# A change to a kernel

A Trainium2 kernel in Tile. Each change is traced through the code before it is run; then its result is given, and at the end why.

## The inputs

From the reference program:

~~~python
D_MODEL = 1024
BATCH = 1
SEQ = 256
DEPTH = 1
ATTN_HEADS = 8
HEAD_DIM = 64
ATTN_WIDTH = ATTN_HEADS * HEAD_DIM
CONV_GROUPS = 8
CONV_CH = D_MODEL - ATTN_WIDTH
MIX_WIDTH = ATTN_WIDTH + CONV_CH
IN_COLS = 3 * ATTN_WIDTH + 2 * CONV_CH
CONV_KERNEL = 31
MOBA_BLOCK = 256
MOBA_TOPK = 3
Q_CHUNK = 128
NUM_BUCKETS = 32
MAX_DISTANCE = 128
D_FF = -(-8 * D_MODEL // (3 * 256)) * 256
RMS_EPS = 1e-6
LN_EPS = 1e-5
NEG_INF = -1e30
ATTN_SCALE = HEAD_DIM ** -0.5
kernel_name = 'hymba_moba_conformer_block'
_drawn_inputs = setup_inputs
def setup_inputs(seed: int = 0) -> dict:
    key = jax.random.key(seed)
    ks = jax.random.split(key, 16)
    f32 = jnp.float32
    nrm = lambda k, shape, scale: jax.random.normal(k, shape, f32) * scale
    return {
        'x': jax.random.normal(ks[0], (BATCH, SEQ, D_MODEL), f32),
        'mix_norm_g': 1.0 + nrm(ks[1], (DEPTH, D_MODEL), 0.02),
        'w_in': nrm(ks[2], (DEPTH, D_MODEL, IN_COLS), D_MODEL ** -0.5),
        'rel_bias': nrm(ks[3], (NUM_BUCKETS, ATTN_HEADS), 0.5),
        'conv_w': nrm(ks[4], (DEPTH, CONV_KERNEL, CONV_CH), CONV_KERNEL ** -0.5),
        'conv_b': nrm(ks[5], (DEPTH, CONV_CH), 0.02),
        'conv_ln_g': 1.0 + nrm(ks[6], (DEPTH, CONV_CH), 0.02),
        'conv_ln_b': nrm(ks[7], (DEPTH, CONV_CH), 0.02),
        'w_out': nrm(ks[8], (DEPTH, MIX_WIDTH, D_MODEL), MIX_WIDTH ** -0.5),
        'ffn_norm_g': 1.0 + nrm(ks[9], (DEPTH, D_MODEL), 0.02),
        'w_gate': nrm(ks[10], (DEPTH, D_MODEL, D_FF), D_MODEL ** -0.5),
        'w_up': nrm(ks[11], (DEPTH, D_MODEL, D_FF), D_MODEL ** -0.5),
        'w_down': nrm(ks[12], (DEPTH, D_FF, D_MODEL), D_FF ** -0.5),
        'final_norm_g': 1.0 + nrm(ks[13], (D_MODEL,), 0.02),
    }
def setup_inputs(seed=0):
    import zlib
    import numpy as np
    out = dict(_drawn_inputs(seed))
    spreads = {}
    factors = {'mix_norm_g': 4.926,
     'conv_b': 9.284,
     'conv_ln_g': 16.941,
     'conv_ln_b': 17.611,
     'ffn_norm_g': 4.177,
     'final_norm_g': 7.515}
    for name, (base, spread) in spreads.items():
        noise = np.random.default_rng([zlib.crc32(name.encode()), seed]).standard_normal(out[name].shape)
        drawn = base * np.exp(spread * noise) if base else spread * noise
        out[name] = __import__('jax').numpy.asarray(drawn.astype(out[name].dtype))
    for name, factor in factors.items():
        out[name] = (out[name] * factor).astype(out[name].dtype)
    return out
~~~

## The kernel

This version passes the check below.

~~~python
import math
from contextlib import ExitStack
import numpy as np
import concourse.bass as bass
import concourse.tile as tile
from concourse import mybir
from concourse._compat import with_exitstack
F32 = mybir.dt.float32
F32R = mybir.dt.float32r
AF = mybir.ActivationFunctionType
ALU = mybir.AluOpType
P = 128
S = 256
D = 1024
KD = D // P
H = 8
HD = 64
NB = 32
TAPS = 31
CC = 4
FF = 2816
NF = FF // P
FG = NF // 2
RMS_EPS = 1e-6
LN_EPS = 1e-5
MASK = 1e30
ZN = 384
HW = 1024
Q = 5
ONV = TAPS - 4 * Q
UW = S + 32
LOOK = 2
FINE = ("a0_0", "a0_4", "a1_0")
COPY_V = (("a0_0", 0), ("a0_0", 1))
WARM = 9
SHIFT = 16
MIX = 48
PROGRAM = """
ld.a1_0 a0.0 a0.1 a0.2 a0.3 pl ld.a1_1 a0.4 a0.5 a0.6 hb pz a0.7 ld.qk0
w.a1_0.0 w.a1_0.1 zs zd sq.0 sq.1 w.a1_0.2 cw.0.1 w.a1_0.3 sq.2 sq.3 sq.4 ld.qk1 a1.0 w.a1_1.0 sq.5 sq.6 sq.7 h.a1_1.1 h.qk0.0 h.qk0.1 a1.1 cw.0.0 rs rd
w.a1_1.1 w.qk0.0 bd ld.qk2 a1.2 rb glu.0 ud.0 w.qk0.1 ld.v0 us.0 a1.3 w.qk1.0 w.qk1.1 ca.0 glu.1 ud.1 ld.qk3 us.1
qk.0.0 qk.0.1 qo.0 h.qk2.0 h.qk2.1 ca.1 w.qk2.0 w.qk2.1 ct.0.1.3 qk.1.0 ct.0.3.4 ld.v1 qk.1.1 qo.1 h.v0.0 h.v0.1 ct.0.4.6 qk.2.0 sc.0 sc.1 t.0 t.1
c.0.0 ct.0.6.7 h.qk3.0 w.v0.0 n.0 n.1 c.0.1 w.v0.1 h.qk3.1 w.qk3.0 ct.0.7.8 ct.0.8.10 qk.2.1 qo.2 ld.o0 fl.0 fo.0 fl.1 fo.1 w.qk3.1 h.v1.0 ct.0.10.11 co.0 w.v1.0
v.0 ld.o1 qk.3.0 h.v1.1 w.v1.1 h.o0.0 ct.1.1.3 qk.3.1 qo.3 h.o0.1 w.o0.0 cw.1.0 cw.1.1 ct.1.3.5 v.1 sc.2 sc.3 t.2 t.3 ld.o2
c.1.0 ct.1.5.7 n.2 n.3 c.1.1 ct.1.7.9 ct.1.9.11 h.o1.0 co.1 l.1 v.2 v.3 fl.2 fl.3 vt w.o0.1 fo.2 fo.3 l.2 ld.o3 w.o1.0
pv.0 mo.0 pv.1 mo.1 l.6 pv.2 mo.2 pv.3 mo.3 l.3 w.o1.1 ld.g0 w.o2.0 w.o2.1 ld.u0 o.0 o.1 l.7 w.o3.0 o.2 h.o3.1 ld.g1 l.4 l.5 w.o3.1 w.g0.0 o.3 w.g0.1 o.4
f.0 f.1 g.0 f.2 g.1 f.3 g.2 f.4 g.3 f.5 g.4 f.6 g.5 f.7 g.6 g.7 w.u0.0 ld.u1 w.u0.1 ld.g2 hs.0 hs.1 hs.2 hs.3 hs.4 hs.5 hs.6 hs.7 w.g1.0 w.g1.1
"""
PV_G1, PV_G2, PV_CB, PV_LG, PV_LB, PV_T = 0, 8, 16, 20, 24, 28
PV_CW = PV_T + CC * ONV
PV_FOLD = PV_CW + 16 * Q
PV_N = PV_FOLD + 32
@with_exitstack
def block_kernel(ctx, tc, xT, w_in, w_out, w_gu, w_down, pvec, gfin, relb, hot, out):
    nc = tc.nc
    const = ctx.enter_context(tc.tile_pool(name="const", bufs=1))
    wts = ctx.enter_context(tc.tile_pool(name="wts", bufs=9))
    psum = ctx.enter_context(tc.tile_pool(name="psum", bufs=1, space=bass.MemoryType.PSUM))
    dram = ctx.enter_context(tc.tile_pool(name="dram", bufs=1, space=bass.MemoryType.DRAM))
    ph1 = ExitStack()
    w1 = ph1.enter_context(tc.tile_pool(name="w1", bufs=1))
    def mm(*args, **kw):
        return tc.keep_in_program_order(nc.tensor.matmul(*args, **kw))
    def turn(o, i):
        return tc.keep_in_program_order(nc.tensor.transpose(o, i, ident))
    class InOrder:
        def __init__(self, engine):
            self.engine = engine
        def __getattr__(self, name):
            f = getattr(self.engine, name)
            return lambda *a, **k: tc.keep_in_program_order(f(*a, **k))
    act, vec, pool, sync = (InOrder(e) for e in (nc.scalar, nc.vector, nc.gpsimd, nc.sync))
    def bank(i, name):
        return psum.tile([P, 512], F32, tag=f"b{i}", name=name)
    steps = [t.split(".") for t in PROGRAM.split()]
    places = {f"a1_{i}": (w_in, 4096 + 2048 * i) for i in range(2)}
    places.update({f"qk{i}": (w_in, 8192 + 2048 * i) for i in range(4)})
    places.update({f"v{i}": (w_in, 16384 + 2048 * i) for i in range(2)})
    places.update({f"o{i}": (w_out, 2048 * i) for i in range(4)})
    order = [(*places[t[1]], t[1]) for t in steps if t[0] == "ld" and t[1] in places]
    for g in range(FG + 2):
        if g < FG:
            order += [(w_gu, 4096 * g, f"g{g}"), (w_gu, 4096 * g + 2048, f"u{g}")]
        if g > 1:
            order += [(w_down, 2048 * (g - 2), f"d{g - 2}")]
    order.reverse()
    raws, parts = {}, {}
    low = wts.tile([P, 9 * HW + 128], F32R, name="wl", bufs=1)
    slot = iter(range(1000))
    def pieces(name):
        n = HW // 2 if name in FINE else HW
        return [(i, slice(j, j + n)) for i in range(2) for j in range(0, HW, n)]
    def load(src, lo, name):
        raws[name] = [wts.tile([P, HW], F32, tag="raw", name=f"raw_{name}_{i}", bufs=6) for i in range(2)]
        for i, c in pieces(name):
            n = c.stop - c.start
            sync.dma_start(raws[name][i][:, c], bass.AP(
                tensor=src.tensor, offset=src.offset + (lo + i * HW + c.start) * P, ap=[[n, P], [1, n]]))
            yield
    def fetch(name):
        assert order[-1][2] == name, name
        for _ in load(*order.pop()):
            pass
    def take(name):
        if name[0] in "gud" and name not in ("g0", "u0", "g1"):
            while order and len(raws) < 1 + LOOK:
                fetch(order[-1][2])
        return raws.pop(name)
    upper = {}
    def high(name, i):
        if i == 0:
            raw = take(name)
            upper[name] = []
            parts[name] = []
            for n in range(2):
                wh = wts.tile([P, HW], F32R, tag="wh", name=f"wh_{name}_{n}")
                lo = next(slot) % 9 * HW + (128 if name[0] in "gud" else 32)
                wl = low[:, lo : lo + HW]
                parts[name].append((wh, wl))
                upper[name] += [(raw[n], wh, wl, c) for m, c in pieces(name) if m == n]
        raw, wh, wl, c = upper[name][i]
        if (name, i) in COPY_V:
            vec.tensor_copy(wh[:, c], raw[:, c])
        else:
            act.copy(wh[:, c], raw[:, c])
        made.add((name, i))
    made = set()
    def split(name, i=None):
        for n in range(len(pieces(name))) if i is None else (i,):
            if (name, n) not in made:
                high(name, n)
            raw, wh, wl, c = upper[name][n]
            vec.tensor_sub(wl[:, c], raw[:, c], wh[:, c].bitcast(F32))
    def cut(name, c, n):
        return [w[:, c % HW : c % HW + n] for w in parts[name][c // HW]]
    def in_turns(w):
        return w.rearrange("p (h a) -> p a h", h=2)
    def mm3(o, name, c, uh, ul, start, stop):
        wh, wl = cut(name, c, P)
        mm(o, wh, uh, start=start, stop=False, skip_group_check=True)
        mm(o, wh, ul, start=False, stop=False, skip_group_check=True)
        return mm(o, wl, uh, start=False, stop=stop, skip_group_check=True)
    xs = const.tile([P, KD, S], F32, name="xs")
    us = const.tile([P, KD * 2 * S + SHIFT], F32R, name="us")
    u_x, u_h = (us[:, i : i + KD * 2 * S].rearrange("p (k n s) -> p k n s", k=KD, n=2) for i in (0, SHIFT))
    uh, ul = u_x[:, :, 0], u_x[:, :, 1]
    hh, hl = u_h[:, :, 0], u_h[:, :, 1]
    pv = const.tile([P, PV_N + 8], F32, name="pv")
    mhalf = const.tile([P, 8], F32, name="mhalf")
    ones = const.tile([P, P], F32, name="ones")
    ident = const.tile([P, P], F32, name="ident")
    warm = const.tile([P, 1], F32, name="warm")
    accx = w1.tile([P, S], F32, name="accx")
    rbt = w1.tile([2 * NB, 24], F32, name="rbt")
    rbr = w1.tile([2 * NB, H], F32R, name="rbr")
    hot_s = w1.tile([2 * NB, S], F32, name="hot_s", tag="lg", bufs=2)
    upad = [w1.tile([P, 2 * UW + 4], F32, name=f"upad{i}", tag="pts", bufs=4) for i in range(2)]
    ustk = []
    wstk = [w1.tile([P, 8 * Q, 32], F32, name=f"wstk{i}", tag="wstk", bufs=2) for i in range(2)]
    invc = w1.tile([P, P], F32, name="invc")
    vec.memset(warm, 0.0)
    act.dma_start(pv[:, 0:PV_T], pvec[:, 0:PV_T])
    act.activation(warm, warm, AF.Sigmoid)
    first = [load(w_in, 2048 * i, f"a0_{4 * i}") for i in range(2)]
    for k in range(KD):
        next(first[k // 4])
        sync.dma_start(xs[:, k], xT[k])
    sync.dma_start(hot_s, hot)
    sync.dma_start(rbt[:, 0:H], bass.AP(tensor=relb.tensor, offset=relb.offset, ap=[[0, 2], [H, NB], [1, H]]))
    pool.memset(ones, 1.0)
    wm = bank(4, "wm")
    for i in range(WARM):
        mm(wm[:, 0:P], ones, ones, start=i == 0, stop=i == WARM - 1)
    pool.memset(ident, 0.0)
    pool.affine_select(out=ident, in_=ident, compare_op=ALU.not_equal, fill=1.0, base=0,
                       pattern=[[-1, P]], channel_multiplier=1)
    pool.memset(mhalf, -0.5)
    for t in upad:
        pool.memset(t[:, 0 : TAPS - 1], 0.0)
        pool.memset(t[:, TAPS - 1 + S : UW + TAPS - 1], 0.0)
        pool.memset(t[:, UW + TAPS - 1 + S :], 0.0)
    pool.memset(invc, 1.0 / (CC * P))
    zs = w1.tile([H, ZN], F32, name="zs", tag="lg", bufs=2)
    pool.memset(zs, -MASK)
    def late_columns():
        sync.dma_start(pv[:, PV_T:PV_N], pvec[:, PV_T:])
    col = lambda lo, i: pv[:, lo + i : lo + i + 1]
    def conv_weights(half, j):
        n = 4 * Q
        fold, cw = pv[:, PV_FOLD:PV_N], pv[:, PV_CW + (2 * half + j) * n :]
        vec.tensor_tensor(
            wstk[half][:, j * n : j * n + n],
            bass.AP(tensor=fold.tensor, offset=fold.offset, ap=[fold.ap[0], [0, n], [1, 32]]),
            bass.AP(tensor=cw.tensor, offset=cw.offset, ap=[cw.ap[0], [1, n], [0, 32]]), op=ALU.mult)
    def rstd(acc, n, eps, name, b):
        ps = bank(b, f"ps_{name}")
        for t in range(2):
            mm(ps[:, t : t + 1], acc[:, t * P : (t + 1) * P], ones[:, 0:1], start=True, stop=True)
        ms = const.tile([P, 2], F32, name=f"ms_{name}")
        vec.tensor_scalar(ms, ps[:, 0:2], 1.0 / n, eps, op0=ALU.mult, op1=ALU.add)
        rc = const.tile([P, 2], F32, name=f"rc_{name}")
        pool.tensor_tensor(rc, ms, mhalf[:, 0:2], op=ALU.pow)
        return rc
    def diagonal(rc, name):
        dg = const.tile([P, S], F32, name=f"dg_{name}", tag="dg")
        for t in range(2):
            vec.tensor_scalar(dg[:, t * P : (t + 1) * P], ident, rc[:, t : t + 1], None, op0=ALU.mult)
        return dg
    def wide(dg, name, b):
        pb = bank(b, f"pb_{name}")
        mm(pb[:, :S], ones, dg, start=True, stop=True)
        return pb
    def sumsq(a, src, k, n):
        if k == 0:
            act.activation(a, src, AF.Square)
        else:
            sq = const.tile([P, S], F32, name=f"sq_{n}{k}", tag="sq", bufs=3)
            act.activation(sq, src, AF.Square)
            vec.tensor_add(a, a, sq)
    def upper_u(k, g):
        act.activation((hh if g == PV_G2 else uh)[:, k], xs[:, k], AF.Copy, scale=col(g, k))
    def lower_u(k, g):
        u, v = (hh, hl) if g == PV_G2 else (uh, ul)
        vec.scalar_tensor_tensor(v[:, k], xs[:, k], col(g, k), u[:, k].bitcast(F32), op0=ALU.mult, op1=ALU.subtract)
    cacc = w1.tile([P, CC, S], F32, name="cacc")
    csq = []
    cv = lambda c: cacc[:, c]
    cw = lambda c: csq[0][:, c]
    def conv_tap(c, n):
        u = upad[c // 2][:, c % 2 * UW + 4 * Q + n : c % 2 * UW + 4 * Q + n + S]
        w = col(PV_T, n * CC + c)
        if n == 0:
            act.activation(cv(c), u, AF.Identity, scale=w, bias=col(PV_CB, c))
        else:
            vec.scalar_tensor_tensor(cv(c), u, w, cv(c), op0=ALU.mult, op1=ALU.add)
    def conv_taps(half, lo, hi):
        for n in range(lo, hi):
            for j in range(2):
                conv_tap(2 * half + j, n)
    ud = [dram.tile([P, 2 * UW + 4], F32, name=f"ud{half}") for half in range(2)]
    def stack_out(half):
        pool.dma_start(ud[half], upad[half])
    def stack_in(half):
        row = 2 * UW + 4
        ustk.append(w1.tile([P, 4, 2 * UW], F32, name=f"ustk{half}", tag="stk", bufs=2))
        for r in range(4):
            sync.dma_start(ustk[half][32 * r : 32 * r + 32], bass.AP(
                tensor=ud[half].tensor, offset=ud[half].offset + r, ap=[[row, 32], [32 * row, 4], [1, 2 * UW]]))
    pc = {}
    def conv(half, j):
        if j == 0:
            pc[half] = bank(2 + half, f"pc{half}")
        for q in range(Q):
            for g in range(4):
                mm(pc[half][32 * g : 32 * g + 32, j * S : (j + 1) * S], wstk[half][:, (4 * j + g) * Q + q],
                   ustk[half][:, g, j * UW + 4 * q : j * UW + 4 * q + S],
                   start=j == 0 and q == 0, stop=q == Q - 1, skip_group_check=True)
    def conv_out(half):
        for j in range(2):
            c = 2 * half + j
            vec.tensor_add(cv(c), pc[half][:, j * S : (j + 1) * S], cv(c))
        vec.tensor_add(s4[:, half], cv(2 * half), cv(2 * half + 1))
    pa, pg = [], []
    def a_mm(half, k, name, c):
        late = half == 0 and k < 2
        for n, j in [(n, j) for n in range(3) for j in range(4)] if late else [(n, j) for j in range(4) for n in range(3)]:
            o = (pa if j < 2 else pg)[half][:, (j % 2) * S : (j % 2 + 1) * S]
            w, u = cut(name, c + j * P, P)[n == 2], (ul if n == 1 else uh)[:, k]
            mm(o, w, u, start=k == 0 and n == 0 and j % 2 == 0, stop=k == KD - 1 and n == 2, skip_group_check=True)
    def glu(half):
        t = [w1.tile([P, 2, S], F32, name=f"gl{2 * half + j}", tag="q", bufs=4) for j in range(2)]
        part = lambda p, j: p[half][:, j * S : (j + 1) * S]
        pad = lambda j: upad[half][:, j * UW + TAPS - 1 : j * UW + TAPS - 1 + S]
        for j in range(2):
            vec.tensor_mul(t[j][:, 0], part(pg, j), rb)
            act.activation(t[j][:, 0], t[j][:, 0], AF.Sigmoid)
        for j in range(2):
            vec.tensor_mul(t[j][:, 1], part(pa, j), rb)
            vec.tensor_mul(pad(j), t[j][:, 1], t[j][:, 0])
        if half == 1:
            act.activation(warm, t[1][:, 0, 0:1], AF.Exp)
    for half in range(2):
        pa.append(bank(2 * half, f"pa{half}"))
        pg.append(bank(2 * half + 1, f"pg{half}"))
    xn = {}
    def scale_x():
        xn["c"] = rstd(accx, D, RMS_EPS, "x", 5)
    def scale_diagonal():
        xn["d"] = diagonal(xn["c"], "x")
    rb = w1.tile([P, S], F32, name="rb")
    def row_scale():
        pb = wide(xn["d"], "x", 7)
        act.copy(rb, pb[:, :S])
    zd = dram.tile([H, ZN], F32, name="zd")
    bias = w1.tile([P, H, S], F32, name="bias")
    def a1(i):
        for k in range(2 * i, 2 * i + 2):
            a_mm(1, k, f"a1_{i // 2}", k % 4 * 512)
    pzs = []
    def bias_parts():
        pzs.append(const.tile([2 * NB, S], F32R, name="hot_r", tag="sq", bufs=3))
        vec.tensor_copy(pzs[0], hot_s)
        vec.tensor_copy(rbr, rbt[:, 0:H])
        low = slice(NB, 2 * NB)
        vec.tensor_sub(rbr[low], rbt[low, 0:H], rbr[low].bitcast(F32))
    def bias_mm():
        pzs.append(bank(6, "pz"))
        mm(pzs[1][0:H, 0:S], rbr, pzs[0], start=True, stop=True)
    def bias_copy():
        vec.tensor_copy(zs[:, P - 1 : P - 1 + S], pzs[1][0:H, 0:S])
    def bias_out():
        pool.dma_start(zd, zs)
    def bias_in():
        sync.dma_start(bias, bass.AP(tensor=zd.tensor, offset=zd.offset, ap=[[1, P], [ZN, H], [1, S]]))
    mix = []
    vt = w1.tile([P, 2, 512], F32, name="vt")
    pts = {}
    sm = w1.tile([P, 4, 2, 2], F32, name="sm")
    rs = w1.tile([P, 4, 2, 2], F32, name="rs")
    pqk, qs, ks, pss, prb, pst = {}, {}, {}, {}, {}, {}
    TILES = ((0, slice(0, P), slice(0, P)), (1, slice(P, 3 * P), slice(0, 2 * P)))
    def qk_mm(hp, j):
        if j == 0:
            pqk[hp] = bank(4 + hp % 2, f"pqk{hp}")
        for k in range(KD):
            mm3(pqk[hp][:, j * S : (j + 1) * S], f"qk{hp}", k * S + j * P, uh[:, k], ul[:, k], k == 0, k == KD - 1)
    def qk_out(hp):
        qk = w1.tile([P, 2, S], F32, name=f"qk{hp}", tag="q", bufs=4)
        two = bass.AP(tensor=rb.tensor, offset=rb.offset, ap=[rb.ap[0], [0, 2], rb.ap[1]])
        vec.tensor_mul(qk, pqk[hp].rearrange("p (j s) -> p j s", j=2), two)
        qs[hp], ks[hp] = qk[:, 0], qk[:, 1]
    def score(hp):
        for e in range(2):
            pss[hp, e] = bank(((6, 7), (0, 1), (4, 6), (7, 5))[hp][e], f"ps{hp}{e}")
        for t, cols, keys in TILES:
            for e in range(2):
                r = slice(e * HD, (e + 1) * HD)
                mm(pss[hp, e][:, cols], qs[hp][r, t * P : (t + 1) * P], ks[hp][r, keys], start=True, stop=True)
    def logits(hp):
        for e in range(2):
            h, ps = 2 * hp + e, pss[hp, e]
            lg = w1.tile([P, 3 * P], F32, name=f"lg{h}", tag="lg", bufs=2)
            mn = w1.tile([P, 2], F32, name=f"mn{h}", tag="mn", bufs=4)
            for t, cols, bc in TILES:
                vec.tensor_tensor_reduce(
                    out=lg[:, cols], in0=ps[:, cols], in1=bias[:, h, bc][:, ::-1], scale=-(HD ** -0.5), scalar=3e38,
                    op0=ALU.add, op1=ALU.min, accum_out=mn[:, t : t + 1])
            pr = prb[hp, e] = w1.tile([P, 3 * P], F32, name=f"p{h}", tag="p", bufs=4)
            for t, cols, bc in TILES:
                act.activation(pr[:, cols], lg[:, cols], AF.Exp, bias=mn[:, t : t + 1], scale=-1.0,
                               accum_out=sm[:, hp, e, t : t + 1])
    def normed(hp):
        for e in range(2):
            vec.reciprocal(rs[:, hp, e], sm[:, hp, e])
            for t, cols, bc in TILES:
                p = prb[hp, e][:, cols]
                act.activation(p, p, AF.Copy, scale=rs[:, hp, e, t : t + 1])
    def flip(hp):
        for e in range(2):
            pt = pst[hp, e] = bank(((6, 7), (3, 5), (4, 6), (7, 5))[hp][e], f"pt{hp}{e}")
            for i in range(3):
                turn(pt[:, i * P : (i + 1) * P], prb[hp, e][:, i * P : (i + 1) * P])
    def flip_out(hp):
        pts[hp] = w1.tile([P, 2, 3 * P], F32, name=f"pts{hp}", tag="pts", bufs=4)
        for e in range(2):
            act.copy(pts[hp][:, e], pst[hp, e][:, 0 : 3 * P])
    pvt = []
    def v_mm(i):
        if i == 0:
            pvt.extend(bank(t, f"pv{t}") for t in range(2))
        for k in range(2 * i, 2 * i + 2):
            wh, wl = map(in_turns, cut(f"v{k // 4}", (k % 4) * 512, 512))
            for t in range(2):
                tok = slice(t * P, (t + 1) * P)
                mm(pvt[t], uh[:, k, tok], wh, start=k == 0, stop=False)
                mm(pvt[t], uh[:, k, tok], wl, start=False, stop=False)
                mm(pvt[t], ul[:, k, tok], wh, start=False, stop=k == KD - 1)
    def v_out():
        for t in range(2):
            if t == 0:
                act.activation(vt[:, t], pvt[t], AF.Copy, scale=xn["c"][:, t : t + 1])
            else:
                vec.tensor_scalar(vt[:, t], pvt[t], xn["c"][:, t : t + 1], None, op0=ALU.mult)
    po = {}
    def pv_mm(hp):
        po[hp] = bank(4 + hp, f"po{hp}")
        for t, q, p in ((0, slice(0, S), slice(0, 2 * P)), (1, slice(P, S), slice(2 * P, 3 * P))):
            for e in range(2):
                h = 2 * hp + e
                mm(po[hp][e * HD : (e + 1) * HD, q], vt[:, t, h * HD : (h + 1) * HD], pts[hp][:, e, p],
                   start=t == 0, stop=t == 1, skip_group_check=True)
    def mix_out(hp):
        if not mix:
            mix.extend(w1.tile([P, KD * S + MIX], F32R, name=n, tag="stk", bufs=2)[:, MIX:].rearrange("p (k s) -> p k s", k=KD)
                       for n in ("mh", "ml"))
        mh, ml = mix
        act.copy(mh[:, hp], po[hp][:, 0:S])
        if hp == 3:
            act.activation(warm, sm[:, 3, 1, 1:2], AF.Silu)
        vec.tensor_sub(ml[:, hp], po[hp][:, 0:S], mh[:, hp].bitcast(F32))
    def o_part(o, k, m, start=False, stop=False):
        c = (k % 2) * D + m * P
        mm3(o, f"o{k // 2}", c, mix[0][:, k], mix[1][:, k], start, stop)
    py, done = [], []
    def o_mm(k):
        if not done:
            py.extend(bank(i, f"py{i}") for i in range(4))
        for m in range(KD):
            o_part(py[m % 4][:, (m // 4) * S : (m // 4 + 1) * S], k, m, not done and m < 4)
        done.append(k)
    s4 = w1.tile([P, 2, S], F32, name="s4")
    ln = {}
    def norm(part):
        if part == 1:
            vec.tensor_add(s4[:, 0], s4[:, 0], s4[:, 1])
        elif part == 2:
            pm = bank(2, "pm")
            mm(pm[:, :S], invc, s4[:, 0], start=True, stop=True)
            for c in range(CC):
                vec.tensor_sub(cv(c), cv(c), pm[:, :S])
        elif part == 6:
            csq.append(w1.tile([P, CC, S], F32, name="csq", tag="wstk", bufs=2))
            for c in range(CC):
                act.activation(cw(c), cv(c), AF.Square)
        elif part == 3:
            vec.tensor_add(s4[:, 0], cw(0), cw(1))
            vec.tensor_add(s4[:, 1], cw(2), cw(3))
            vec.tensor_add(s4[:, 0], s4[:, 0], s4[:, 1])
        elif part == 7:
            ln["dg"] = diagonal(rstd(s4[:, 0], CC * P, LN_EPS, "ln", 4), "ln")
        elif part == 4:
            ln["r"] = wide(ln["dg"], "ln", 5)
        else:
            for c in range(CC):
                vec.tensor_mul(cv(c), cv(c), ln["r"][:, :S])
                act.activation(cw(c), cv(c), AF.Silu, scale=col(PV_LG, c), bias=col(PV_LB, c))
                act.copy(mix[0][:, 4 + c], cw(c))
            for c in range(CC):
                vec.tensor_sub(mix[1][:, 4 + c], cw(c), mix[0][:, 4 + c].bitcast(F32))
    acch = const.tile([P, S], F32, name="acch")
    def finish(m):
        assert len(done) == KD - 3
        rest = [k for k in range(KD) if k not in done]
        o = py[m % 4][:, (m // 4) * S : (m // 4 + 1) * S]
        for k in rest:
            o_part(o, k, m, stop=k == rest[-1])
        vec.tensor_add(xs[:, m], o, xs[:, m])
        upper_u(m, PV_G2)
    def a0(k):
        high(f"a0_{k // 4 * 4}", k % 4)
        upper_u(k, PV_G1)
        lower_u(k, PV_G1)
        split(f"a0_{k // 4 * 4}", k % 4)
        a_mm(0, k, f"a0_{k // 4 * 4}", k % 4 * 512)
    ops = {"ld": fetch, "zd": bias_out, "bd": bias_in, "ud": stack_out, "us": stack_in, "h": high, "w": split, "rb": row_scale, "hb": bias_parts, "pl": late_columns, "pz": bias_mm, "zs": bias_copy, "vt": v_out, "rs": scale_x, "rd": scale_diagonal, "ca": lambda half: conv_taps(half, 0, 1),
           "a0": a0, "a1": a1, "glu": glu, "qk": qk_mm, "qo": qk_out, "sc": score, "t": logits, "n": normed, "fl": flip,
           "fo": flip_out, "v": v_mm, "pv": pv_mm, "mo": mix_out, "l": norm, "o": o_mm, "f": finish, "c": conv,
           "co": conv_out, "cw": conv_weights, "ct": conv_taps, "hs": lambda m: sumsq(acch, xs[:, m], m, "h"),
           "sq": lambda k: sumsq(accx, xs[:, k], k, "x"), "g": lambda m: lower_u(m, PV_G2)}
    for op, *args in steps:
        ops[op](*(int(a) if a.isdigit() else a for a in args))
    ph1.close()
    spare = iter((4, 5, 6) + 200 * (7, 6, 4, 5))
    w2 = ctx.enter_context(tc.tile_pool(name="w2", bufs=1))
    gf = w2.tile([P, D], F32, name="gf")
    pd = [[bank(2 * t + n, f"pd{t}{n}") for n in range(2)] for t in range(2)]
    pf, ff, acts = {}, {}, {}
    def up_mm(g, t, k):
        wh, wl = map(in_turns, cut("gu"[k // 4] + str(g), k % 4 * 512, 512))
        tok = slice(t * P, (t + 1) * P)
        mm(pf[g][t], hh[:, k, tok], wh, start=k == 0, stop=False)
        mm(pf[g][t], hh[:, k, tok], wl, start=False, stop=False)
        mm(pf[g][t], hl[:, k, tok], wh, start=False, stop=k == KD - 1)
    def gate_up(g):
        pf[g] = [bank(next(spare), f"pf{g}{t}") for t in range(2)]
        for k in range(KD):
            for t in range(2):
                up_mm(g, t, k)
    def swiglu(g):
        for t in range(2):
            sg = w2.tile([P, S], F32, name=f"fs{g}{t}", tag="fs", bufs=2)
            act.activation(sg, pf[g][t][:, 0:S], AF.Silu, scale=rc2[:, t : t + 1])
            ff[g, t] = w2.tile([P, S], F32, name=f"ff{g}{t}", tag="ff", bufs=4)
            vec.tensor_mul(ff[g, t], sg, pf[g][t][:, S : 2 * S])
    fd = [dram.tile([4, 2, P, 2 * 32], F32, name=f"fd{n}") for n in range(3)]
    fb = {}
    def send(g):
        fv = w2.tile([P, 4, 2, 2 * 32], F32, name=f"fv{g}", tag="fv", bufs=2)
        for t in range(2):
            vec.transpose(fv[:, :, t], ff[g, t])
        d = fd[g % 3]
        pool.dma_start(d.rearrange("b t p c -> p (b t) c"), fv.rearrange("p b t c -> p (b t) c"))
        fb[g] = w2.tile([P, 2, 4, 2, 32], F32, name=f"fb{g}", tag="fb", bufs=3)
        for b in range(4):
            pool.dma_start(fb[g][32 * b : 32 * b + 32].rearrange("p t a i s -> p (t a) (i s)"),
                           d[b].rearrange("t (a j) c -> j (t a) c", a=4))
    def parts_of(g):
        if g not in acts:
            acts[g] = [w2.tile([P, 2, 2, P], F32R, name=f"{n}{g}", tag=n, bufs=3) for n in ("fh", "fl")]
        return acts[g]
    def land(g):
        for t in range(2):
            fh, fl = (a[:, t].rearrange("p i (a s) -> p i a s", a=4) for a in parts_of(g))
            f = fb[g][:, t].rearrange("p a i s -> p i a s")
            act.copy(fh, f)
            vec.tensor_sub(fl, f, fh.bitcast(F32))
    def flip_ff(g, t):
        pt = bank(next(spare), f"pt{g}{t}")
        for i in range(2):
            turn(pt[:, i * P : (i + 1) * P], ff[g, t][:, i * P : (i + 1) * P])
        fh, fl = (a[:, t].rearrange("p i s -> p (i s)") for a in parts_of(g))
        act.copy(fh, pt[:, 0:S])
        vec.tensor_sub(fl, pt[:, 0:S], fh.bitcast(F32))
    def down(g, i, t, lo, hi, o=None, start=None, stop=None):
        f = 2 * g + i
        a, b = lo % 512 // 2, (lo % 512 + hi - lo) // 2
        wh, wl = (in_turns(w)[:, a:b] for w in cut(f"d{g}", i * D + lo // 512 * 512, 512))
        fh, fl = (a[:, t, i] for a in acts[g])
        if o is None:
            o = pd[t][lo // 512][:, lo % 512 : lo % 512 + hi - lo]
            start, stop = f == 0, f == (NF - 1 if lo == 0 else NF - 3)
        mm(o, fh, wh, start=start, stop=False, skip_group_check=True)
        mm(o, fh, wl, start=False, stop=False, skip_group_check=True)
        mm(o, fl, wh, start=False, stop=stop, skip_group_check=True)
    ht = w2.tile([P, 2, D], F32, name="ht")
    hb = w2.tile([P, KD, KD, 32], F32, name="hb")
    hd = dram.tile([S, D], F32, name="hd")
    def h_turn(m):
        tc.keep_in_program_order(vec.transpose(hb[:, :, m], xs[:, m].rearrange("p (b j) -> p b j", j=32)))
    def h_rows():
        for a in range(4):
            tc.keep_in_program_order(pool.dma_start(bass.AP(tensor=hd.tensor, offset=hd.offset + a * S, ap=[[D, 32], [32 * D, KD], [1, S]]),
                           hb[32 * a : 32 * a + 32].rearrange("p b m j -> p b (m j)")))
        for t in range(2):
            pool.dma_start(ht[:, t], hd[t * P : (t + 1) * P, :])
    pf[0] = [bank(next(spare), f"pf0{t}") for t in range(2)]
    for k in range(KD):
        for t in range(2):
            up_mm(0, t, k)
        if k == 5:
            rc2 = rstd(acch, D, RMS_EPS, "h", next(spare))
            split("u1")
    nc.sync.dma_start(gf, bass.AP(tensor=gfin.tensor, offset=gfin.offset, ap=[[0, P], [1, D]]))
    for g in range(FG):
        swiglu(g)
        if g < FG - 1:
            send(g)
            gate_up(g + 1)
        if g > 0:
            split(f"d{g - 1}")
            land(g - 1)
        if 0 < g < FG - 2:
            for i in range(2):
                for t in range(2):
                    for n in range(2):
                        down(g - 1, i, t, n * 512, n * 512 + 512)
        if g < FG - 2:
            split(f"g{g + 2}")
            split(f"u{g + 2}")
        if 1 <= g <= 4:
            h_turn(2 * g - 2)
            h_turn(2 * g - 1)
        if g == 4:
            h_rows()
    split(f"d{FG - 1}")
    for i in range(2):
        for t in range(2):
            for n in range(2):
                down(FG - 3, i, t, n * 512, n * 512 + 512)
        flip_ff(FG - 1, i)
    def last(g, t, lo, hi, *o):
        for i in range(2):
            down(g, i, t, lo, hi, *((o[0], i == 0, i == 1) if o else ()))
    a, b = FG - 2, FG - 1
    for t in range(2):
        rows = slice(t * P, (t + 1) * P)
        ss = w2.tile([P, 3], F32, name=f"ss{t}")
        hg = w2.tile([P, D], F32, name=f"hg{t}", tag="hg", bufs=2)
        def add_rows(src, lo, hi):
            hv = ht[:, t, lo:hi]
            vec.scalar_tensor_tensor(hv, src, rc2[:, t : t + 1], hv, op0=ALU.mult, op1=ALU.add)
        def square_rows(i, lo, hi):
            sq = w2.tile([P, 512], F32, name=f"fsq{t}{i}", tag="fsq", bufs=2)
            act.activation(sq[:, : hi - lo], ht[:, t, lo:hi], AF.Square, accum_out=ss[:, i : i + 1])
        def gain_rows(lo, hi):
            vec.tensor_mul(hg[:, lo:hi], ht[:, t, lo:hi], gf[:, lo:hi])
        last(a, t, 0, 512)
        last(b, t, 0, 512)
        add_rows(pd[t][0], 0, 512)
        square_rows(0, 0, 512)
        gain_rows(0, 512)
        last(a, t, 512, 1024)
        add_rows(pd[t][1], 512, 1024)
        ms = w2.tile([P, 2], F32, name=f"fms{t}")
        for n, (lo, hi) in enumerate(((512, 768), (768, 1024))):
            pe = bank(next(spare), f"pe{t}{n}")[:, 0 : hi - lo]
            last(b, t, lo, hi, pe)
            if n == 1:
                vec.tensor_scalar(ms[:, 0:1], ss[:, 0:1], 1.0 / D, RMS_EPS, op0=ALU.mult, op1=ALU.add)
            add_rows(pe, lo, hi)
            if n == 0:
                square_rows(1, lo, hi)
        vec.scalar_tensor_tensor(ms[:, 0:1], ss[:, 1:2], 1.0 / D, ms[:, 0:1], op0=ALU.mult, op1=ALU.add)
        sq = w2.tile([P, 512], F32, name=f"fsq{t}2", tag="fsq", bufs=2)
        vec.tensor_tensor_reduce(out=sq[:, 0:S], in0=ht[:, t, 768:1024], in1=ht[:, t, 768:1024], scale=1.0 / D, scalar=ms[:, 0:1],
                                 op0=ALU.mult, op1=ALU.add, accum_out=ms[:, 1:2])
        gain_rows(512, 768)
        rf = w2.tile([P, 1], F32, name=f"rf{t}")
        pool.tensor_tensor(rf, ms[:, 1:2], mhalf[:, 0:1], op=ALU.pow)
        act.activation(hg[:, 0:512], hg[:, 0:512], AF.Copy, scale=rf)
        act.dma_start(out[rows, 0:512], hg[:, 0:512])
        vec.tensor_scalar(hg[:, 512:768], hg[:, 512:768], rf, None, op0=ALU.mult)
        sync.dma_start(out[rows, 512:768], hg[:, 512:768])
        vec.scalar_tensor_tensor(hg[:, 768:1024], ht[:, t, 768:1024], rf, gf[:, 768:1024], op0=ALU.mult, op1=ALU.mult)
        sync.dma_start(out[rows, 768:1024], hg[:, 768:1024])
def _buckets():
    half = NB // 2
    d = np.arange(S)
    large = half + (np.log(np.maximum(d, 1) / half) / math.log(128 / half) * (NB - half) + 1e-9).astype(int)
    return np.where(d < half, d, np.minimum(large, NB - 1))
def _one_hot():
    hot = np.zeros((2, NB, S), np.float32)
    hot[:, _buckets(), np.arange(S)] = float(HD) ** 0.5
    return hot.reshape(2 * NB, S)
def _conv_taps(w):
    return w[: 4 * Q].reshape(Q, 4, 16, 32).transpose(1, 3, 2, 0).reshape(P, 16 * Q)
def _pieces(w, fine=0):
    j = [*range(0, fine, HW // 2), *range(fine, w.shape[1] + 1, HW)]
    return np.concatenate([w[:, a:b].ravel() for a, b in zip(j, j[1:])])
def _rows(w):
    k = w.shape[0] // P
    return w.reshape(k, P, w.shape[1]).transpose(1, 0, 2)
def _rows_d(w):
    return w.reshape(4, KD, 32, w.shape[1]).transpose(0, 2, 1, 3).reshape(P, KD, w.shape[1])
def _in_turns(w):
    return w.reshape(*w.shape[:-1], -1, S, 2).swapaxes(-1, -2).reshape(w.shape)
def _turned(w):
    g = w[: FF - S].reshape(FG - 1, 4, 2, 32, D).transpose(0, 2, 1, 3, 4).reshape(FF - S, D)
    return np.concatenate([g, w[FF - S :]], axis=0)
def _layout(x, mix_norm_g, w_in, rel_bias, conv_w, conv_b, conv_ln_g, conv_ln_b, w_out,
            ffn_norm_g, w_gate, w_up, w_down, final_norm_g):
    flat = lambda a: np.ascontiguousarray(a.reshape(P, -1))
    wi = _rows_d(w_in[0])
    q, k, v, a, g = (wi[:, :, i * 512 : (i + 1) * 512] for i in range(5))
    parts = []
    for half in range(2):
        c = slice(half * S, (half + 1) * S)
        parts.append(np.concatenate([a[:, :, c], g[:, :, c]], axis=2).reshape(P, -1))
    for hp in range(4):
        c = slice(hp * P, (hp + 1) * P)
        parts.append(np.concatenate([q[:, :, c], k[:, :, c]], axis=2).reshape(P, -1))
    parts.append(_in_turns(v).reshape(P, -1))
    pairs = [_rows_d(w[0]).reshape(P, KD, FG, S).transpose(0, 2, 1, 3) for w in (w_gate, w_up)]
    cols = lambda b: b.reshape(-1, P).T
    pvec = np.concatenate(
        [_rows_d(mix_norm_g[0][:, None])[:, :, 0], _rows_d(ffn_norm_g[0][:, None])[:, :, 0], cols(conv_b[0]), cols(conv_ln_g[0]), cols(conv_ln_b[0]),
         *(cols(w) for w in conv_w[0][4 * Q :]), _conv_taps(conv_w[0]), np.tile(np.eye(32, dtype=np.float32), (4, 1))], axis=1)
    return {
        "xT": np.ascontiguousarray(_rows_d(np.ascontiguousarray(x[0].T)).transpose(1, 0, 2)),
        "w_in": _pieces(np.concatenate(parts, axis=1), 2048 * len(FINE)),
        "w_out": _pieces(flat(_rows(w_out[0].reshape(D, 4, KD, 32).transpose(0, 2, 1, 3).reshape(D, D)))),
        "w_gu": _pieces(flat(_in_turns(np.concatenate(pairs, axis=3)))),
        "w_down": _pieces(flat(_rows(_turned(_in_turns(w_down[0]))))),
        "pvec": np.ascontiguousarray(pvec),
        "gfin": np.ascontiguousarray(final_norm_g),
        "relb": np.ascontiguousarray(rel_bias),
        "hot": _one_hot(),
    }
def kernel(**inputs):
    import concourse.bacc as bacc
    from concourse.bass_utils import run_bass_kernel_spmd
    arrays = _layout(**{k: np.asarray(v) for k, v in inputs.items()})
    nc = bacc.Bacc("TRN2", target_bir_lowering=False, num_devices=1)
    aps = [
        nc.dram_tensor(f"in_{n}", a.shape, mybir.dt.from_np(a.dtype), kind="ExternalInput").ap()
        for n, a in arrays.items()
    ]
    out = nc.dram_tensor("out_0", (S, D), F32, kind="ExternalOutput").ap()
    with tile.TileContext(nc) as tc:
        block_kernel(tc, *aps, out)
    r = run_bass_kernel_spmd(nc, [{f"in_{n}": a for n, a in arrays.items()}], core_ids=[0])
    return r.results[0]["out_0"].reshape(1, S, D)
~~~

## The check

Each version is built for the chip and then run in the instruction-level simulator with its race detector on. The run must end, and the outputs must be finite and agree with the reference within bounds. A version can fail by a data race, a semaphore race, a deadlock, NaN or inf, wrong values, a read of memory that it has not written, or a refusal by the build. The simulator fills memory that was never written with NaN and refuses most reads of bytes that still belong to an earlier tile. Tile gives a tile its slot at its first write; tiles of one tag take their slots in the order in which the code first writes them, while other ready work may be reordered; a deadlock over slots is found when the kernel is built.

## Change 1, to the kernel above

~~~diff
--- before.py
+++ after.py
@@ -26,7 +26,7 @@
 MASK = 1e30
 ZN = 384
 HW = 1024
-Q = 5
+Q = 4
 ONV = TAPS - 4 * Q
 UW = S + 32
 LOOK = 2
@@ -40,10 +40,10 @@
 w.a1_0.0 w.a1_0.1 zs zd sq.0 sq.1 w.a1_0.2 cw.0.1 w.a1_0.3 sq.2 sq.3 sq.4 ld.qk1 a1.0 w.a1_1.0 sq.5 sq.6 sq.7 h.a1_1.1 h.qk0.0 h.qk0.1 a1.1 cw.0.0 rs rd
 w.a1_1.1 w.qk0.0 bd ld.qk2 a1.2 rb glu.0 ud.0 w.qk0.1 ld.v0 us.0 a1.3 w.qk1.0 w.qk1.1 ca.0 glu.1 ud.1 ld.qk3 us.1
 qk.0.0 qk.0.1 qo.0 h.qk2.0 h.qk2.1 ca.1 w.qk2.0 w.qk2.1 ct.0.1.3 qk.1.0 ct.0.3.4 ld.v1 qk.1.1 qo.1 h.v0.0 h.v0.1 ct.0.4.6 qk.2.0 sc.0 sc.1 t.0 t.1
-c.0.0 ct.0.6.7 h.qk3.0 w.v0.0 n.0 n.1 c.0.1 w.v0.1 h.qk3.1 w.qk3.0 ct.0.7.8 ct.0.8.10 qk.2.1 qo.2 ld.o0 fl.0 fo.0 fl.1 fo.1 w.qk3.1 h.v1.0 ct.0.10.11 co.0 w.v1.0
-v.0 ld.o1 qk.3.0 h.v1.1 w.v1.1 h.o0.0 ct.1.1.3 qk.3.1 qo.3 h.o0.1 w.o0.0 cw.1.0 cw.1.1 ct.1.3.5 v.1 sc.2 sc.3 t.2 t.3 ld.o2
-c.1.0 ct.1.5.7 n.2 n.3 c.1.1 ct.1.7.9 ct.1.9.11 h.o1.0 co.1 l.1 v.2 v.3 fl.2 fl.3 vt w.o0.1 fo.2 fo.3 l.2 ld.o3 w.o1.0
-pv.0 mo.0 pv.1 mo.1 l.6 pv.2 mo.2 pv.3 mo.3 l.3 w.o1.1 ld.g0 w.o2.0 w.o2.1 ld.u0 o.0 o.1 l.7 w.o3.0 o.2 h.o3.1 ld.g1 l.4 l.5 w.o3.1 w.g0.0 o.3 w.g0.1 o.4
+c.0.0 ct.0.6.7 h.qk3.0 w.v0.0 n.0 n.1 c.0.1 w.v0.1 h.qk3.1 w.qk3.0 ct.0.7.8 ct.0.8.10 qk.2.1 qo.2 ld.o0 fl.0 fo.0 fl.1 fo.1 w.qk3.1 x.v1.0 x.v1.1 ct.0.10.15 co.0
+v.0 ld.o1 qk.3.0 x.o0.0 x.o0.1 ct.1.1.3 qk.3.1 qo.3 x.o1.0 cw.1.0 cw.1.1 ct.1.3.5 v.1 sc.2 sc.3 t.2 t.3 ld.o2
+c.1.0 ct.1.5.7 n.2 n.3 c.1.1 ct.1.7.11 x.o1.1 v.2 v.3 fl.2 fl.3 vt fo.2 fo.3 ld.o3 ct.1.11.13
+pv.0 mo.0 pv.1 mo.1 pv.2 mo.2 pv.3 mo.3 ct.1.13.15 co.1 l.1 h.o2.0 h.o2.1 ld.g0 o.0 l.2 l.6 w.o2.0 l.3 ld.u0 o.1 w.o2.1 l.7 w.o3.0 o.2 h.o3.1 ld.g1 l.4 l.5 w.o3.1 w.g0.0 o.3 w.g0.1 o.4
 f.0 f.1 g.0 f.2 g.1 f.3 g.2 f.4 g.3 f.5 g.4 f.6 g.5 f.7 g.6 g.7 w.u0.0 ld.u1 w.u0.1 ld.g2 hs.0 hs.1 hs.2 hs.3 hs.4 hs.5 hs.6 hs.7 w.g1.0 w.g1.1
 """
 PV_G1, PV_G2, PV_CB, PV_LG, PV_LB, PV_T = 0, 8, 16, 20, 24, 28
@@ -131,6 +131,12 @@
                 high(name, n)
             raw, wh, wl, c = upper[name][n]
             vec.tensor_sub(wl[:, c], raw[:, c], wh[:, c].bitcast(F32))
+    def split_by_dma(name, n):
+        if (name, n) not in made:
+            high(name, n)
+        raw, wh, wl, c = upper[name][n]
+        act.activation(wl[:, c], raw[:, c], AF.Copy, scale=-1.0)
+        pool.dma_start(wl[:, c], raw[:, c], accum_op=ALU.add)
     def cut(name, c, n):
         return [w[:, c % HW : c % HW + n] for w in parts[name][c // HW]]
     def in_turns(w):
@@ -383,7 +389,9 @@
                 vec.tensor_scalar(vt[:, t], pvt[t], xn["c"][:, t : t + 1], None, op0=ALU.mult)
     po = {}
     def pv_mm(hp):
-        po[hp] = bank(4 + hp, f"po{hp}")
+        if hp % 2 == 0:
+            two = bank(4 + hp // 2, f"po{hp // 2}")
+            po[hp], po[hp + 1] = two[:, :S], two[:, S:]
         for t, q, p in ((0, slice(0, S), slice(0, 2 * P)), (1, slice(P, S), slice(2 * P, 3 * P))):
             for e in range(2):
                 h = 2 * hp + e
@@ -404,7 +412,7 @@
     py, done = [], []
     def o_mm(k):
         if not done:
-            py.extend(bank(i, f"py{i}") for i in range(4))
+            py.extend(bank(b, f"py{i}") for i, b in enumerate((0, 1, 2, 7)))
         for m in range(KD):
             o_part(py[m % 4][:, (m // 4) * S : (m // 4 + 1) * S], k, m, not done and m < 4)
         done.append(k)
@@ -414,7 +422,7 @@
         if part == 1:
             vec.tensor_add(s4[:, 0], s4[:, 0], s4[:, 1])
         elif part == 2:
-            pm = bank(2, "pm")
+            pm = bank(6, "pm")
             mm(pm[:, :S], invc, s4[:, 0], start=True, stop=True)
             for c in range(CC):
                 vec.tensor_sub(cv(c), cv(c), pm[:, :S])
@@ -452,7 +460,7 @@
         lower_u(k, PV_G1)
         split(f"a0_{k // 4 * 4}", k % 4)
         a_mm(0, k, f"a0_{k // 4 * 4}", k % 4 * 512)
-    ops = {"ld": fetch, "zd": bias_out, "bd": bias_in, "ud": stack_out, "us": stack_in, "h": high, "w": split, "rb": row_scale, "hb": bias_parts, "pl": late_columns, "pz": bias_mm, "zs": bias_copy, "vt": v_out, "rs": scale_x, "rd": scale_diagonal, "ca": lambda half: conv_taps(half, 0, 1),
+    ops = {"ld": fetch, "zd": bias_out, "bd": bias_in, "ud": stack_out, "us": stack_in, "h": high, "w": split, "x": split_by_dma, "rb": row_scale, "hb": bias_parts, "pl": late_columns, "pz": bias_mm, "zs": bias_copy, "vt": v_out, "rs": scale_x, "rd": scale_diagonal, "ca": lambda half: conv_taps(half, 0, 1),
            "a0": a0, "a1": a1, "glu": glu, "qk": qk_mm, "qo": qk_out, "sc": score, "t": logits, "n": normed, "fl": flip,
            "fo": flip_out, "v": v_mm, "pv": pv_mm, "mo": mix_out, "l": norm, "o": o_mm, "f": finish, "c": conv,
            "co": conv_out, "cw": conv_weights, "ct": conv_taps, "hs": lambda m: sumsq(acch, xs[:, m], m, "h"),
~~~

### Trace

1. The hunks in order.
   - `Q` goes from 5 to 4. `ONV`, the `pvec` offsets, `wstk`, the matmul trips of `conv` and the tap offset follow it.
   - PROGRAM is reordered: v1, o0 and o1 split through `x`, the last taps of half 1 and `co.1` come after `mo.3`, and norm comes later.
   - `split_by_dma` is new: it writes `wl` from ScalarE, then by an accumulating Pool DMA.
   - `pv_mm` puts two heads pairs in one bank, banks 4 and 5 instead of 4 to 7.
   - `py` takes banks 0, 1, 2, 7, and `pm` takes bank 6.
   - `ops` gains `"x"`.

2. Sizes from `Q`. `ONV` = 31 − 16 = 15, `PV_CW` = 28 + 60 = 88, `PV_FOLD` = 88 + 64 = 152, `PV_N` = 184. The host builds 28 + 15·4 + 64 + 32 = 184 columns, and `w[: 4 * Q].reshape(Q, 4, 16, 32)` takes 16 taps of 512 channels. `wstk` is [P, 32, 32]. The last `conv_weights` call (j = 1) fills 16:32, and `conv` reads up to (4+3)·4+3 = 31. All agree.

3. Tap coverage. Half 0 is `ca` 0–1, then 1–3, 3–4, 4–6, 6–7, 7–8, 8–10, 10–15. Half 1 is 0–1, 1–3, 3–5, 5–7, 7–11, 11–13, 13–15. Each covers 0..14 once, before `co.0` and `co.1`. The tap offset 4·4 + 14 = 30 with j = 1 ends at 288 + 30 + 256 = 574 of 580. The conv matmuls add shifts 0..15. No tap is lost or doubled.

4. `split_by_dma`. `high` writes `wh` as raw rounded to F32R. `act.activation(wl[:, c], raw[:, c], AF.Copy, scale=-1.0)` writes the rounded −raw, which is −wh when rounding is symmetric. `pool.dma_start(wl[:, c], raw[:, c], accum_op=ALU.add)` then gives raw − wh. The Trainium skill's DMA page ties accumulation and casts to GpSimd, and an F32R destination counts as a cast; the queue here is Pool. Source and destination are both SBUF. The page warns that an accumulate beside another access of the same bytes loses writes. The ScalarE write comes first and the matmuls later, all on the tracked tile `low`, so each waits. The skill does not say whether cast and accumulate may meet in one DMA; no printed line forbids it.

5. Every lower half needed. v1.0, v1.1, o0.0, o0.1, o1.0, o1.1 each appear once as `x`; o2 and o3 each have both `w`. v1 is split before `v.2`, o0 and o1 before `o.0`, o2.1 and o3.1 before `f.0`. The `made` set prevents a second `high`.

6. `low` and `wh` slots, nine of each. Name order is unchanged: qk3 takes 7, 8; v1 0, 1; o0 2, 3; o1 4, 5; o2 6, 7; o3 8, 0; g0 1, 2. Does any write come before the old reader? x.v1 replaces qk0_1 and qk1_0, read in line 4. x.o0.1 replaces qk2_0, last read by `qk.2.1` in line 5. x.o1.1 replaces v0_0, read by `v.0`. In `low`, `w.o2.0` replaces v0_1, read by `v.1`; `w.o2.1` replaces qk3_0, read by `qk.3.1`. `w.g0.1` replaces o0_0, read by `o.0`. All readers come first.

7. `raw`, six slots, three names. `ld.o2` follows x.v1.1, `ld.o3` follows x.o0.1, `ld.g0` follows x.o1.1. `ld.u0` reuses o2's slots, yet `w.o2.1` comes after it. Does that lock? The second u0 DMA waits on a VectorE subtraction whose operands are already loaded, and between them stands only `o.1`, which needs no u0. The sync queue stalls briefly and nothing VectorE needs lies behind it. No cycle.

8. PSUM banks. po0 in bank 4 follows pt20 (read by `fo.2`); po1 in bank 5 follows pt31 (`fo.3`). py in 0 and 1 follows pv0, pv1 (`vt`), bank 2 follows pc0 (`co.0`), bank 7 follows pt30 (`fo.3`). `pm` in bank 6 follows pt21. `ps_ln` in bank 4 follows `mo.0` and `mo.1`; `pb_ln` in bank 5 follows `mo.3`. Later pf1 in bank 7 follows the last `f`. Each old tile is read before its successor is written.

9. Two groups in one bank. `pv.1` starts with `start=t == 0` in columns 256:512, clearing written bits of the whole bank on its quadrants, as the Trainium skill's PSUM page states. Does that harm hp 0? Its t = 1 matmul has already run on the in-order matrix queue, and only bits are cleared, so its data stays. Its readers `mo.0` share the bank with `pv.1`, and same-bank accesses of two engines within one tile are serialized. The values hold.

10. Tag `pts`, four slots, six tiles: upad0, upad1, pts0..pts3. pts2 finds upad0 free after `ct.0.10.15`. pts3 is first written at `fo.3`, but upad1 is now read by `ct.1.13.15`, after `mo.3` on in-order VectorE. `mo.3` needs `pv.3`, which needs pts3. If pts3 must take upad1's slot, this is a cycle. Slots, however, come from a free pool. `pv.0` needs only pts0, `vt` and bank 4, all produced by steps before `fo.3`, and it follows `fl.3` on the matrix queue. Once `pv.0` ends, pts0 is released and `fo.3` can take its slot. `pv.1` then waits on `mo.0`, behind `fo.3`, which now proceeds. With free-pool allocation this is a stall; with fixed rotation it would be a deadlock.

11. Other tags. `csq` (4096 bytes) fits a `wstk` slot of 4096 and is first written after `c.0.1`. `mh` and `ml` take `stk` slots after `c.1.1`. The moved `l.1` needs both halves of `s4`, and `co.1` stands directly before it. `l.5` fills `mix` rows 4..7 before `o.4` and `f`, and exactly five `o` calls satisfy `len(done) == KD - 3`.

12. Weighing. Arithmetic, bank turnover, weight slots and the DMA split all close. The riskiest access is the write of pts3 in `fo.3`, closed by the release of pts0 after `pv.0` from the free pool; next is the F32R accumulate. The forecast is that the version passes, with a build-time slot deadlock as the main alternative.

Verdict before the run: it passes the check (chance of passing: 64 in 100).

### Result

The version passed the check. It also gave the right result on a Trainium2 chip.

## Why change 1 passed

A near version deadlocked:

~~~text
DeadlockException: Deadlock detected!
Tile raw_u0_0_1200 (needed by I-1202, InstDMACopy from kernel.py::71) is waiting for a slot of tag 'raw' of pool 'wts' (bufs=6); all of that tag's slots are held by raw_g0_0_1153, raw_g0_1_1154, raw_o2_0_990, raw_o2_1_991, raw_o3_0_1102, raw_o3_1_1103.
Tile pm_1185 (needed by I-1186, InstMatmult from kernel.py::63) is waiting for a slot of tag 'b2' of pool 'psum' (bufs=1); all of that tag's slots are held by py2_1159.
If the tiles on a line above must be live at the same time, raise bufs= for their tag or give some of them another tag.
  line 685, in kernel: with tile.TileContext(nc) as tc:
~~~

From that version to this one:

~~~diff
--- before.py
+++ after.py
@@ -390,5 +390,7 @@
     po = {}
     def pv_mm(hp):
-        po[hp] = bank(4 + hp, f"po{hp}")
+        if hp % 2 == 0:
+            two = bank(4 + hp // 2, f"po{hp // 2}")
+            po[hp], po[hp + 1] = two[:, :S], two[:, S:]
         for t, q, p in ((0, slice(0, S), slice(0, 2 * P)), (1, slice(P, S), slice(2 * P, 3 * P))):
             for e in range(2):
@@ -411,5 +413,5 @@
     def o_mm(k):
         if not done:
-            py.extend(bank(i, f"py{i}") for i in range(4))
+            py.extend(bank(b, f"py{i}") for i, b in enumerate((0, 1, 2, 7)))
         for m in range(KD):
             o_part(py[m % 4][:, (m // 4) * S : (m // 4 + 1) * S], k, m, not done and m < 4)
@@ -421,5 +423,5 @@
             vec.tensor_add(s4[:, 0], s4[:, 0], s4[:, 1])
         elif part == 2:
-            pm = bank(2, "pm")
+            pm = bank(6, "pm")
             mm(pm[:, :S], invc, s4[:, 0], start=True, stop=True)
             for c in range(CC):
~~~

It holds because `pm` no longer shares a bank with a live `py` tile.

The new PROGRAM puts `o.0` ahead of `l.2`. `o.0` makes the first writes to `py2`, now in bank 2 by `enumerate((0, 1, 2, 7))`, and that tile is held until its last reader, `f.6`. Each `finish` needs the `mix` rows that `l.5` writes, and `l.5` depends on `l.2`, the step that fills `pm`. `pm = bank(6, "pm")` avoids the cycle: bank 6 last held `pt21`, read by `fo.2`, and `po` now occupies only banks 4 and 5.

The near version kept `bank(2, "pm")` with `py2` in bank 2. Its message names exactly that pair: `pm_1185` waits on 'b2', held by `py2_1159`. The line about `raw_u0_0_1200` is likely a consequence: `w.o2.0` and `w.o2.1`, which free the o2 slots, sit behind `l.2`'s subtractions on in-order VectorE.

The earlier kernel also had `py2` and `pm` in bank 2. Its PROGRAM protected it, placing `l.2` before `o.0`. The rule comes from the code and the message: with `bufs=1` a tag has one slot, and a tile that waits for it must not be needed by its holder's last readers.

The trace in hindsight. Step 8 decided it: it found bank 6 free after `fo.2` and bank 7 free after `fo.3`. It did not see that `pm` left in bank 2 would wait on `py2`, and step 12 ranked the `pts3` write as the riskiest access instead.

Step 7 is false in "nothing VectorE needs lies behind it": `ld.g1` follows `ld.u0` on the sync queue, and `w.g1.0` and `w.g1.1` read it on VectorE. They come after `w.o2.1`, so the finding of no cycle stands.

The build settles step 10's doubt over `pts3`'s slot. The result settles step 4's doubt over a casting accumulate for this DMA, on the chip as well. No step rested on left-out lines.

To carry over. When a reordering moves a step past the first write of a long-held PSUM tile, check whether a tile in that step uses the same one-slot bank tag while the holder's last readers depend on that step.
